# A change to a kernel

A Trainium2 kernel in Tile. Each change is traced through the code before it is run; then its result is given, and at the end why.

## The inputs

From the reference program:

~~~python
D_MODEL = 1024
BATCH = 1
SEQ = 512
DEPTH = 1
HEAD_DIM = 64
N_HEADS_FOX = 8
N_HEADS_DSA = 8
N_IDX_HEADS = 8
IDX_DIM = 64
TOPK_MAX = 256
Q_BLOCK = 128
N_BUCKETS = 32
MAX_DISTANCE = 128
D_FF = 2816
EPS = 1e-6
NEG_INF = -1e30
FOX_W = N_HEADS_FOX * HEAD_DIM
DSA_W = N_HEADS_DSA * HEAD_DIM
IDX_Q_W = N_IDX_HEADS * IDX_DIM
IN_SPLITS = (FOX_W, FOX_W, FOX_W, N_HEADS_FOX,
             DSA_W, HEAD_DIM, HEAD_DIM,
             IDX_Q_W, IDX_DIM, N_IDX_HEADS,
             D_MODEL, D_MODEL)
IN_WIDTH = 3 * FOX_W + N_HEADS_FOX + DSA_W + 2 * HEAD_DIM + IDX_Q_W + IDX_DIM + N_IDX_HEADS + 2 * D_MODEL
kernel_name = "hybrid_fox_dsa_macaron_gated"
_drawn_inputs = setup_inputs
def setup_inputs(seed: int = 0) -> dict:
    key = jax.random.key(seed)
    ks = jax.random.split(key, 24)
    f32 = jnp.float32
    def dense(k, fan_in, fan_out):
        return jax.random.normal(k, (fan_in, fan_out), f32) * fan_in ** -0.5
    def gain(k, n):
        return 1.0 + 0.02 * jax.random.normal(k, (n,), f32)
    return {
        "x": jax.random.normal(ks[0], (BATCH, SEQ, D_MODEL), f32),
        "ffn1_norm": gain(ks[1], D_MODEL),
        "ffn1_w_gate": dense(ks[2], D_MODEL, D_FF),
        "ffn1_w_up": dense(ks[3], D_MODEL, D_FF),
        "ffn1_w_down": dense(ks[4], D_FF, D_MODEL),
        "mix_norm": gain(ks[5], D_MODEL),
        "w_in": dense(ks[6], D_MODEL, IN_WIDTH),
        "b_forget": 1.0 + 0.1 * jax.random.normal(ks[7], (N_HEADS_FOX,), f32),
        "fox_q_norm": gain(ks[8], HEAD_DIM),
        "fox_k_norm": gain(ks[9], HEAD_DIM),
        "dsa_q_norm": gain(ks[10], HEAD_DIM),
        "dsa_k_norm": gain(ks[11], HEAD_DIM),
        "rel_bias": 0.5 * jax.random.normal(ks[12], (N_BUCKETS, N_HEADS_DSA), f32),
        "w_branch_a": dense(ks[13], FOX_W, D_MODEL),
        "w_branch_b": dense(ks[14], DSA_W, D_MODEL),
        "w_out": dense(ks[15], D_MODEL, D_MODEL),
        "ffn2_norm": gain(ks[16], D_MODEL),
        "ffn2_w_gate": dense(ks[17], D_MODEL, D_FF),
        "ffn2_w_up": dense(ks[18], D_MODEL, D_FF),
        "ffn2_w_down": dense(ks[19], D_FF, D_MODEL),
    }
def setup_inputs(seed=0):
    import zlib
    import numpy as np
    out = dict(_drawn_inputs(seed))
    spreads = {}
    factors = {'ffn1_norm': 4.753,
     'mix_norm': 4.041,
     'b_forget': 4.808,
     'fox_q_norm': 8.0,
     'fox_k_norm': 8.0,
     'dsa_q_norm': 8.0,
     'dsa_k_norm': 8.0,
     'ffn2_norm': 7.522,
     'rel_bias': 3.072}
    for name, (base, spread) in spreads.items():
        noise = np.random.default_rng([zlib.crc32(name.encode()), seed]).standard_normal(out[name].shape)
        drawn = base * np.exp(spread * noise) if base else spread * noise
        out[name] = __import__('jax').numpy.asarray(drawn.astype(out[name].dtype))
    for name, factor in factors.items():
        out[name] = (out[name] * factor).astype(out[name].dtype)
    return out
~~~

## The kernel

This version passes the check below. Parts that the changes do not touch are left out, as marked.

~~~python
from contextlib import ExitStack, nullcontext
from itertools import chain, cycle
import numpy as np
import concourse.bass as bass
import concourse.tile as tile
from concourse import mybir
from concourse.masks import make_identity
from concourse._compat import with_exitstack
F32 = mybir.dt.float32
F32R = mybir.dt.float32r
AF = mybir.ActivationFunctionType
OP = mybir.AluOpType
AX = mybir.AxisListType
PSUM = bass.MemoryType.PSUM
P = 128
T = 512
NT = T // P
D = 1024
KD = D // P
DFF = 2816
KF = DFF // P
FILL = (2.1, 2.3, 2.0, 2.0, 1.7, 1.7, 1.7, 1.7, 2.0, 2.0, 1.4, 1.5, 1.2, 1.2, 1.9, 2.3)
FILL_LAST = 0.8
FILL_IX = 0.5
TOPK_PRE, TOPK_BEAT = 1.3, 1
W_COLS, W_AT = 1088, 8
EARLY_GATES = 4
MM = 0.64
WARM = 9
H = 8
DH = 64
TOPK = 128
EPS = 1e-6
BIG = 1e30
S_W = 208
GA = ("g_ffn1", "g_mix", "g_ffn2")
GROUPS = ((0, 8), (8, 16), (16, 22))
PLAIN = {1: 6, 2: 0}
HT = T // 2
HK = KD // 2
@with_exitstack
def tile_hybrid_layer(ctx: ExitStack, tc: tile.TileContext, a: dict):
    nc = tc.nc
    V, S, G, PE = nc.vector, nc.scalar, nc.gpsimd, nc.tensor
    ctx.enter_context(tc.manual_schedule(engines={mybir.EngineType.PE}))
    const = ctx.enter_context(tc.tile_pool(name="const", bufs=1))
    xpool = ctx.enter_context(tc.tile_pool(name="xpool", bufs=1))
    wpool = ctx.enter_context(tc.tile_pool(name="wpool", bufs=3))
    tmp = ctx.enter_context(tc.tile_pool(name="tmp", bufs=6))
    small = ctx.enter_context(tc.tile_pool(name="small", bufs=4))
    psum = ctx.enter_context(tc.tile_pool(name="psum", bufs=1, space=PSUM))
    def acc_tile(name):
        return psum.tile([P, T], F32, tag="acc", bufs=3, name=name)
    def tmp_tile(name):
        return tmp.tile([P, T], F32, tag="t", name=name)
    ones = const.tile([P, P], F32, name="ones")
    G.memset(ones, 1.0)
    idle = psum.tile([P, T], F32, tag="pt", bufs=2, name="idle")
    for _ in range(WARM):
        PE.matmul(idle[:, 0:P], ones, ones, start=True, stop=True)
    ident = const.tile([P, P], F32, name="ident")
    make_identity(nc, ident)
    trin = const.tile([P, P], F32, name="trin")
# ... lines 64 to 66 left out
    cpos = const.tile([P, P], F32, name="cpos")
# ... lines 68 to 70 left out
    nhalf = const.tile([P, 8], F32, name="nhalf")
    G.memset(nhalf, -0.5)
    gains = const.tile([P, 3, KD], F32, name="gains")
    x = [const.tile([P, T], F32, name=f"x{d}") for d in range(KD)]
    hg = const.tile([P, 4], F32, name="hg")
    bf = const.tile([P, H], F32, name="bf")
    xh, xl = [None] * KD, [None] * KD
    def stream(i, dtype, name):
        return xpool.tile([P, 2 * T], dtype, tag=f"X{i}", name=name)
    ssq = [None]
    lo_eng, added = [V], []
    first = None
    raw_tags = cycle(("ra", "rb", "rc"))
    def raw_tile(tag):
        return wpool.tile([P, 1024], F32, tag=tag, bufs=1, name=tag)
    def split_w(raw, f=1024, at=0):
        wh, wl = (wpool.tile([P, W_COLS], F32R, tag=nm, name=nm)[:, at:at + 1024] for nm in ("wh", "wl"))
        S.copy(wh[:, :f], raw[:, :f])
        V.tensor_sub(wl[:, :f], raw[:, :f], wh[:, :f].bitcast(F32))
        return wh, wl
    def load_w(src, n, m, raw=None, at=0, by_dma=False):
        f = n * m
        if raw is None:
            raw = raw_tile(next(raw_tags))
        wh, wl = (wpool.tile([P, W_COLS], F32R, tag=nm, name=nm)[:, at:at + 1024] for nm in ("wh", "wl"))
        with tc.high_priority(offset=1 if first else 30):
            nc.sync.dma_start(raw[:, :f].rearrange("p (n m) -> p n m", n=n), src)
            S.copy(wh[:, :f], raw[:, :f])
            if by_dma:
                S.mul(wl[:, :f], wh[:, :f].bitcast(F32), -1.0)
                added.append(G.dma_start(wl[:, :f].rearrange("p (n m) -> p n m", n=n), src, accum_op=OP.add))
            else:
                lo_eng[0].tensor_sub(wl[:, :f], raw[:, :f], wh[:, :f].bitcast(F32))
        return (wh[:, :f].rearrange("p (n m) -> p n m", n=n),
                wl[:, :f].rearrange("p (n m) -> p n m", n=n))
    def mm3(out, lh, ll, rh, rl, start, stop, **more):
        PE.matmul(out, lh, rh, start=start, stop=False, **more)
        PE.matmul(out, lh, rl, start=False, stop=False, **more)
        PE.matmul(out, ll, rh, start=False, stop=stop, **more)
    def prep(d, gi):
        g = gains[:, gi, d:d + 1]
        if d % 2 == 0:
            for i, (part, nm) in enumerate(((xh, "xh"), (xl, "xl"))):
                t = stream(HK * i + d // 2, F32R, nm)
                part[d], part[d + 1] = t[:, :T], t[:, T:]
        S.mul(xh[d], x[d], g)
        V.scalar_tensor_tensor(xl[d], x[d], g, xh[d].bitcast(F32), op0=OP.mult, op1=OP.subtract)
    def square(d, pool=None):
        sq = (tmp.tile([P, T], F32, tag="ssq", bufs=1, name="ssq") if d == 0 else
              pool.tile([P, T], F32, name=f"sq{d}") if pool else tmp_tile("sq"))
        S.activation(sq, x[d], AF.Square)
        return sq
    def add_square(d, sq=None):
        sq = sq or square(d)
        if d == 0:
            ssq[0] = sq
        else:
            V.tensor_add(ssq[0], ssq[0], sq)
    def norm_stats():
        ps = psum.tile([P, T], F32, tag="pt", bufs=2, name="ps_ssq")
        for t in range(NT):
            PE.matmul(ps[:, t:t + 1], ssq[0][:, t * P:(t + 1) * P], ones[:, 0:1], start=True, stop=True)
        v = small.tile([P, NT], F32, tag="v", name="v")
        V.tensor_scalar(v, ps[:, 0:NT], 1.0 / D, EPS, op0=OP.mult, op1=OP.add)
        r = small.tile([P, NT], F32, tag="rstd", bufs=2, name="rstd")
        G.tensor_tensor(r, v, nhalf[:, 0:NT], op=OP.pow)
        yield r
        pb = psum.tile([P, T], F32, tag="pt", bufs=2, name="ps_rb")
        for t in range(NT):
            PE.transpose(pb[:, t * P:(t + 1) * P], r[:, t:t + 1].to_broadcast([P, P]), ident)
        rb = tmp.tile([P, T], F32, tag="rb", bufs=1, name="rb")
        V.tensor_copy(rb, pb)
        yield rb
    def split_to(parts, src, behind=None):
        h, l = parts
        S.copy(h, src)
        with tc.issue_after(behind.ins) if behind else nullcontext():
            V.tensor_sub(l, src, h.bitcast(F32))
    def fm_product(w, name, midway={}, ps=None):
        ps = acc_tile(name) if ps is None else ps
        for k in range(KD):
            mm3(ps, w[0][:, k], w[1][:, k], xh[k], xl[k], k == 0, k == KD - 1)
            if k in midway:
                midway[k]()
        return ps
    def merge_in(d, ps, neg, lows, parts):
        k, g = d % HK, gains[:, 2, d:d + 1]
        lo, hi = slice(0, HT), slice(HT, T)
        cast = done = None
        def behind(ins):
            return tc.issue_after(ins.ins) if ins else nullcontext()
        def scaled(h, l, cols):
            with behind(cast):
                S.mul(h, x[d][:, cols], g)
            with behind(done):
                V.scalar_tensor_tensor(l, x[d][:, cols], g, h.bitcast(F32), op0=OP.mult, op1=OP.subtract)
        if d < HK:
            V.tensor_add(x[d], ps, x[d])
            xn, ta = tmp_tile("xn"), tmp_tile("ta")
            S.mul(xn[:, hi], x[d][:, hi], g)
            scaled(*parts["b1"], lo)
            V.scalar_tensor_tensor(ta[:, lo], x[d][:, lo], g, xn[:, hi], op0=OP.mult, op1=OP.subtract)
            lows[k] = xn, ta
            add_square(d)
            return None
        (xn, ta), tb = lows[k], tmp_tile("tb")
        V.tensor_add(x[d][:, hi], ps[:, hi], x[d][:, hi])
        first = V.scalar_tensor_tensor(tb[:, lo], x[d][:, hi], neg, ta[:, lo], op0=OP.mult, op1=OP.subtract)
        with behind(first):
            V.tensor_add(x[d][:, lo], ps[:, lo], x[d][:, lo])
        h, l = parts["tb"]
        cast = S.copy(h[:, lo], tb[:, lo])
        V.scalar_tensor_tensor(ta[:, hi], x[d][:, hi], g, xn[:, hi], op0=OP.mult, op1=OP.subtract)
        done = V.tensor_sub(l[:, lo], tb[:, lo], h[:, lo].bitcast(F32))
        with behind(done):
            V.scalar_tensor_tensor(tb[:, hi], x[d][:, lo], neg, tb[:, lo], op0=OP.mult, op1=OP.subtract)
        split_to(parts["ta"], ta, done)
        split_to([z[:, hi] for z in parts["tb"]], tb[:, hi], done)
        scaled(*parts["b2"], slice(0, T))
        with behind(cast):
            sq = square(d)
        with behind(done):
            add_square(d, sq)
        return done
    def halves(pool):
        pool.tile([P, 8], F32, name="pad")
        return {nm: [pool.tile([P, HK * cols], F32R, name=nm + i).rearrange("p (k t) -> p k t", k=HK) for i in "hl"]
                for nm, cols in (("b1", HT), ("tb", T), ("ta", T), ("b2", T))}
    def ffn(n, nxt, parts=lambda d: [slice(0, T)], ops=None, behind=None):
        wg, wu, wp, wd = (a.get(f"w_{nm}{n}") for nm in ("gate", "up", "pair", "down"))
        merged = ops is not None
        plains = PLAIN[n]
        with ExitStack() as ffn_ctx:
            ap = ffn_ctx.enter_context(tc.tile_pool(name=f"ffn{n}", bufs=1))
            act = {}
            if merged:
                ap.tile([P, 56], F32, name="pad")
            else:
                ops = halves(ffn_ctx.enter_context(tc.tile_pool(name=f"halves{n}", bufs=1)))
            def part(nm, k):
                return [t[:, k] for t in ops[nm]]
            def act_tiles(f):
                q, lo = f // 2, next(lo for lo, hi in GROUPS if lo <= f < hi)
                j = q - lo // 2
                if q not in act:
                    act[q] = ([ap.tile([P, 2 * T], F32R, tag=f"a{j}{i}", name=f"a{i}") for i in "hl"]
                              if j < 3 else [stream(6 + i, F32R, "ax") for i in range(2)])
                return [t[:, f % 2 * T:f % 2 * T + T] for t in act[q]]
            def split_act(f, u, late):
                h, l = act_tiles(f)
                S.copy(h, u)
                if late:
                    S.mul(l, h.bitcast(F32), -1.0)
                    G.dma_start(l, u, accum_op=OP.add)
                else:
                    V.tensor_sub(l, u, h.bitcast(F32))
            def activate(f, pg, pu, rb):
                g = tmp_tile("g")
                V.tensor_mul(g, pg, rb)
                S.activation(g, g, AF.Silu)
                u = tmp_tile("u")
                V.tensor_mul(u, pu, rb)
                V.tensor_mul(u, u, g)
                split_act(f, u, 1 < f < plains)
            def combine(k):
                xn = ap.tile([P, 2 * T], F32, tag="rd", name="xn")
                lo, hi = xn[:, :T], xn[:, T:]
                for dst, d in ((lo, k), (hi, k + HK)):
                    V.scalar_tensor_tensor(dst, x[d], gains[:, 0, d:d + 1], rbs[0], op0=OP.mult, op1=OP.mult)
                split_to(part("b1", k), lo[:, :HT])
                yield
                ta, tb = tmp_tile("ta"), tmp_tile("tb")
                V.tensor_sub(ta[:, :HT], lo[:, :HT], lo[:, HT:])
                V.scalar_tensor_tensor(tb[:, :HT], ta[:, :HT], -1.0, hi[:, HT:], op0=OP.mult, op1=OP.subtract)
                V.tensor_sub(ta[:, HT:], hi[:, HT:], lo[:, HT:])
                V.scalar_tensor_tensor(tb[:, HT:], tb[:, :HT], -1.0, hi[:, :HT], op0=OP.mult, op1=OP.subtract)
                split_to(part("tb", k), tb)
# ... lines 248 to 250 left out
                yield
            def moving(nm, half):
                sl = slice(half * HT, half * HT + HT)
                return [t if nm == "b1" else t[:, :, sl] for t in ops[nm]]
# ... lines 255 to 260 left out
                def __init__(self, raw, loads, split, run, frees=""):
                    self.raw, self.loads, self.split, self.run, self.frees = raw, loads, split, run, frees
            free = {"ra", "rb", "rc", "re"} | ({"rd"} if merged else set())
            def plain(src, f, run):
                raw = {}
                def split():
                    return [t[:, :f * P].rearrange("p (n m) -> p n m", n=f) for t in split_w(raw["a"][0], f * P)]
                return Step(raw, [("a", f, src)], split, run, "a")
            pg = [None]
            def run_gate(f):
                def run(w):
                    spare = psum.tile([P, T], F32, tag="s", bufs=2, name="pg2") if (n, f) == (1, 2) else None
                    pg[0] = fm_product(w, "pg", ps=spare)
                return run
            def run_up(f):
                def run(w):
                    if f == 1:
                        pu = fm_product(w, "pu", mid, psum.tile([P, T], F32, tag="s", bufs=2, name="pu1"))
                        activate(0, *pair0, held[0])
                        rbs.append(held[0])
                    else:
                        pu = fm_product(w, "pu")
                    if f == 0:
                        pair0.extend((pg[0], pu))
                    else:
                        activate(f, pg[0], pu, rbs[0])
                return run
            def pair_steps(q, last):
                t, raw = {}, {}
                def view(ps):
                    return ps.rearrange("p (m t) -> p m t", m=2)
                def product(bank, w, b, start):
                    wh, wl = (z.rearrange("p (m k c) -> p m k c", m=2, k=HK) for z in w)
                    for m in range(2):
                        for k in range(HK):
                            mm3(bank[:, m * HT:(m + 1) * HT], wh[:, m, k], wl[:, m, k], b[0][:, k], b[1][:, k],
                                start and m == 0 and k == 0, m == 1 and k == HK - 1, skip_group_check=not start)
                def finish(f, gu):
                    if merged:
                        V.tensor_mul(gu[:, 0], gu[:, 0], held[0])
                    S.activation(gu[:, 0], gu[:, 0], AF.Silu)
                    V.tensor_mul(gu[:, 1], gu[:, 1], gu[:, 0])
                    split_act(f, gu[:, 1], not last)
                def gu_tile():
                    return stream(2 + next(gu_at), F32, "gu").rearrange("p (m t) -> p m t", m=2)
                def split_a():
                    t["s1"] = stream(0, F32, "s1")
                    V.tensor_add(t["s1"], raw["c"][0], raw["d"][0])
                    return split_w(raw["a"][0])
                def split_s2():
                    t["s2"] = stream(1, F32, "s2")
                    V.tensor_add(t["s2"], t["s1"], raw["a"][0])
                    w = split_w(t["s2"])
                    if merged:
                        G.dma_start(t["s2"], load["b"][2], accum_op=OP.add)
                    return w
                def split_s1():
                    with tc.issue_after(behind.ins) if merged and q == 0 else nullcontext():
                        return split_w(t["s1"])
                def split_s3():
                    V.tensor_add(raw["c"][0], raw["c"][0], raw["a"][0])
                    return split_w(raw["c"][0])
                def split_s4():
                    if merged:
                        return split_w(t["s2"])
                    V.tensor_add(t["s2"], t["s2"], raw["b"][0])
                    return split_w(t["s2"])
                def run_a(w):
                    t["A"] = acc_tile("pA")
                    product(t["A"], w, moving("b1", 0), True)
                    t["c1"] = tmp_tile("c1")
                    S.copy(t["c1"], t["A"])
                def run_s2(w):
                    t["B"] = acc_tile("pB")
                    product(t["B"], w, moving("tb", 0), True)
                    if merged and q == 0:
                        next(stats)
                    t["u2"] = tmp_tile("u2")
                    V.tensor_add(t["u2"], t["B"], t["c1"])
                def run_s1(w):
                    t["C"] = acc_tile("pC")
                    product(t["C"], w, moving("ta", 0), True)
                def run_s3(w):
                    product(t["B"], w, moving("ta", 1), False)
                    if merged and q == 0:
                        held.append(next(stats))
                        rbs.append(ap.tile([P, T], F32, name="rbh"))
                        S.mul(rbs[0], held[0], 0.5)
                    u3 = tmp_tile("u3")
                    V.tensor_add(u3, t["B"], t["c1"])
                    t["gu1"], t["gu2"] = gu_tile(), gu_tile()
                    V.scalar_tensor_tensor(t["gu2"][:, :, HT:], view(t["C"]), -1.0, view(u3), op0=OP.mult, op1=OP.subtract)
                def run_b(w):
                    product(t["A"], w, moving("b2", 0), False)
                    S.copy(t["gu1"][:, :, :HT], view(t["A"]))
                def run_d(w):
                    product(t["B"], w, moving("tb", 1), False)
                    V.scalar_tensor_tensor(t["gu2"][:, :, :HT], view(t["B"]), -1.0, view(t["c1"]), op0=OP.mult, op1=OP.subtract)
                    finish(2 * q + 1, t["gu2"])
                def run_s4(w):
                    product(t["C"], w, moving("b2", 1), False)
                    V.tensor_add(t["gu1"][:, :, HT:], view(t["C"]), view(t["u2"]))
                    finish(2 * q, t["gu1"])
                load = {z: (z, 0, wp[q - plains // 2, i]) for i, z in enumerate("abcd")}
                return [Step(raw, [load["c"], load["d"], load["a"]], split_a, run_a),
                        Step(raw, [], split_s2, run_s2),
                        Step(raw, [load["b"]], split_s1, run_s1),
                        Step(raw, [], split_s3, run_s3, "ac"),
                        Step(raw, [], lambda: split_w(raw["b"][0]), run_b, "b" if merged else ""),
                        Step(raw, [], lambda: split_w(raw["d"][0]), run_d, "d"),
                        Step(raw, [], split_s4, run_s4, "" if merged else "b")]
            def run_down(d, lo, hi, open_downs):
                order = [k for k in range(hi - lo - 2)] + [hi - lo - 1, hi - lo - 2]
                end = hi == KF
                def products(w, ps, ks, cols):
                    for k in ks:
                        h, l = act_tiles(lo + k)
                        mm3(ps, w[0][:, k], w[1][:, k], h[:, cols], l[:, cols], k == order[0], k == order[-1])
                def update(d, ps, cols):
                    if merged:
                        yd = tmp_tile("yd")[:, cols]
                        V.tensor_mul(yd, ps, rbs[0][:, cols])
                        V.tensor_add(x[d][:, cols], x[d][:, cols], yd)
                    else:
                        V.scalar_tensor_tensor(x[d][:, cols], ps, 0.5, x[d][:, cols], op0=OP.mult, op1=OP.add)
                    if end:
                        nxt(d, cols)
                def run(w):
                    if d < 2:
                        ps = acc_tile("pd")
                        products(w, ps, order[:-2], slice(0, T))
                        open_downs.append((d, w, ps))
                        if d == 1:
                            for e, w, ps in open_downs:
                                products(w, ps, order[-2:], slice(0, T))
                                update(e, ps, slice(0, T))
                        return
                    for cols in parts(d) if end else [slice(0, T)]:
                        ps = acc_tile("pd")[:, cols]
                        products(w, ps, order, cols)
                        update(d, ps, cols)
                return run
            steps = []
            gu_at = cycle(range(4))
            for lo, hi in GROUPS:
                for f in range(lo, min(hi, plains)):
                    if f or not first:
                        steps += [plain(wg[f], KD, run_gate(f)), plain(wu[f], KD, run_up(f))]
                for q in range(max(lo, plains) // 2, hi // 2):
                    steps += pair_steps(q, 2 * q + 2 == hi)
                open_downs = []
                steps += [plain(wd[d][:, lo:hi], hi - lo, run_down(d, lo, hi, open_downs)) for d in range(KD)]
                steps[1 - KD].ahead = 2
            if first:
                pg[0], pu = acc_tile("pg"), acc_tile("pu")
                for k in range(KD):
                    for ps, w in zip((pg[0], pu), first):
                        PE.matmul(ps, w[k][0], xh[k], start=k == 0, stop=False)
                        PE.matmul(ps, w[k][1], xh[k], start=False, stop=False)
                        PE.matmul(ps, w[k][0], xl[k], start=False, stop=k == KD - 1)
                first.clear()
                pair0.extend((pg[0], pu))
            queue = [(i, ld) for i, st in enumerate(steps) for ld in st.loads]
            ws, used = {}, [*(next(raw_tags) for _ in range(3)), "rd", "re"] if merged else []
            def load():
                i, (key, f, src) = queue.pop(0)
                tag = max(sorted(free), key=lambda z: used[::-1].index(z) if z in used else len(used))
                free.remove(tag)
                used.append(tag)
                t = ap.tile([P, 1024], F32, tag=tag, name=tag) if tag in ("rd", "re") else raw_tile(tag)
                steps[i].raw[key] = t, tag
                nc.sync.dma_start(t[:, :f * P].rearrange("p (n m) -> p n m", n=f) if f else t, src)
            def look_ahead(i):
                for j in range(i, min(i + steps[i].ahead, len(steps))):
                    if j not in ws:
                        while queue and queue[0][0] <= j:
                            load()
                        ws[j] = steps[j].split()
                        free.update(steps[j].raw[z][1] for z in steps[j].frees)
                while queue and queue[0][0] <= i + 6 and free:
                    load()
            for i, st in enumerate(steps):
                look_ahead(i)
                st.run(ws[i])
                if rbs and combos:
                    for _ in range(2):
                        if next(combos, "end") == "end":
                            combos = None
                            free.add("rd")
                            break
    first = [[], []]
    with tc.tile_pool(name="begin", bufs=1) as bp, tc.manual_schedule(
            engines={mybir.EngineType.SP, mybir.EngineType.Activation, mybir.EngineType.DVE}):
        squares = []
        S.dma_start(x[0], a["x"][:, 0, :])
        for d in range(KD):
            for dst, src, at in zip(first, ("w_gate1", "w_up1"), ({0: (0, 2), 2: (2, 8)}, {1: (0, 4), 4: (4, 8)})):
                if d in at:
                    lo, hi = at[d]
                    w = load_w(a[src][0][:, lo:hi], hi - lo, P, bp.tile([P, 1024], F32, name=f"raw{d}"))
                    dst += [(w[0][:, k], w[1][:, k]) for k in range(hi - lo)]
            if d:
                nc.sync.dma_start(x[d], a["x"][:, d, :])
            else:
                nc.sync.dma_start(gains, a["gains"])
            prep(d, 0)
            if d > 3:
                squares.append(square(d - 4, bp))
        squares += [square(d, bp) for d in range(4, KD)]
        for d in range(KD):
            add_square(d, squares[d])
    nc.sync.dma_start(hg, a["hgain"])
    nc.sync.dma_start(bf, a["bforget"])
    gq = const.tile([P, 2], F32, name="gq")
    V.tensor_scalar(gq, hg[:, 0:2], -0.125, None, op0=OP.mult)
    ffn(1, lambda d, cols: (prep(d, 1), add_square(d)))
    with ExitStack() as merge_ctx, ExitStack() as mix_ctx, ExitStack() as att_ctx:
        mp = mix_ctx.enter_context(tc.tile_pool(name="mix", bufs=1))
        at = att_ctx.enter_context(tc.tile_pool(name="att", bufs=1))
        lo_eng[0] = G
        norm = norm_stats()
        rt = rb = None
        tn, fv, iq, pA, ga, gb = {}, {}, [], [], [], []
        sg = at.tile([P, NT, S_W - 128], F32, name="sg")
        sd = [at.tile([P, NT, 2, DH], F32, tag="cb", bufs=2, name="sd") for _ in range(2)]
        dkh = at.tile([P, T], F32R, name="dkh")
        dkl = at.tile([P, T], F32R, name="dkl")
        dvv = at.tile([P, NT, P], F32R, name="dvv")
        cum = at.tile([P, NT, H], F32, name="cum")
        ncum = at.tile([P, NT, H], F32, name="ncum")
        dram = att_ctx.enter_context(tc.tile_pool(name="dram", bufs=1, space=bass.MemoryType.DRAM))
        cum_rows = dram.tile([H, T], F32, name="cum_rows")
        wi = at.tile([P, NT, H], F32, name="wi")
        sc = [None] + [at.tile([P, P * (i + 1)], F32, name=f"sc{i}") for i in range(1, NT)]
        marks = []
        def mark(ins, late):
            marks.append((prod.total + late, ins))
        def evac_split(ps, g, hi, lo):
            S.mul(hi, ps, g)
            mark(V.scalar_tensor_tensor(lo, ps, g, hi.bitcast(F32), op0=OP.mult, op1=OP.subtract), 1.0)
        def qk_scale(src, nh):
            sq = tmp_tile("sqh")
            S.activation(sq[:, :nh * DH], src, AF.Square)
            ss = small.tile([P, 8], F32, tag="ss", name="ss")
            V.tensor_reduce(ss[:, :nh], sq[:, :nh * DH].rearrange("p (h d) -> p h d", d=DH), axis=AX.X, op=OP.add)
            ins = V.tensor_scalar(ss[:, :nh], ss[:, :nh], 1.0 / DH, EPS, op0=OP.mult, op1=OP.add)
            mark(ins, 3.5)
            r = small.tile([P, 8], F32, tag="rh", name="rh")
            G.tensor_tensor(r[:, :nh], ss[:, :nh], nhalf[:, :nh], op=OP.pow)
            return r
        def transposed(cols, name):
            ps = psum.tile([P, T], F32, tag="pt", bufs=2, name=name)
            for t in range(NT):
                PE.transpose(ps[:, t * P:(t + 1) * P], cols(t), ident)
            return ps
        def stack_split(ps, nm):
            out = []
            for hf in range(2):
                own, oth = sides(hf)
                st = at.tile([P, T], F32R, tag=nm[hf], bufs=2, name="st")
                S.copy(st[own], ps[own])
                V.tensor_sub(st[oth], ps[own], st[own].bitcast(F32))
                out.append(st)
            return out
        def sides(hf):
            return slice(hf * DH, hf * DH + DH), slice(DH - hf * DH, P - hf * DH)
        def split_own(ps, g, own, hi, lo):
            S.mul(hi, ps[own], g[own])
            mark(V.scalar_tensor_tensor(lo, ps[own], g[own], hi.bitcast(F32), op0=OP.mult, op1=OP.subtract), 1.0)
        def stack_mm(out, st, k, i, n):
            b = slice(i * P, (i + 1) * P)
            PE.matmul(out[:, :n], st[:, b], k[0][:, :n], start=True, stop=False)
            PE.matmul(out[:, :n], st[:, b], k[1][:, :n], start=False, stop=True)
        def fm_proj(w, moving, kn, done):
            def run():
                ps = acc_tile("ps_f")
                wh, wl = w()
                for k in range(kn):
                    mm3(ps, wh[:, k], wl[:, k], moving[0][k], moving[1][k], k == 0, k == kn - 1)
                    if k < kn - 1:
                        yield MM
                done(ps)
                yield MM
            return run
        def tm_proj(ws, cols, done):
            def run():
                ps = [acc_tile("ps_t")[:, :2 * cols].rearrange("p (u c) -> p u c", u=2) for _ in range(2)]
                for c in range(2):
                    wh, wl = ws[c]()
                    for t in range(NT):
                        for kk in range(4):
                            k = 4 * c + kk
                            mm3(ps[t // 2][:, t % 2], xh[k][:, t * P:(t + 1) * P], xl[k][:, t * P:(t + 1) * P],
                                wh[:, kk], wl[:, kk], k == 0 and t % 2 == 0, k == KD - 1 and t % 2 == 1)
                            if (c, t, kk) != (1, 3, 3):
                                yield MM / 2
                done(ps)
                yield MM / 2
            return run
        chunks = []
        def weight(src, n, m, at=0, by_dma=False):
            me = len(chunks)
            chunks.append([(src, n, m, None, at, by_dma), None])
            def take():
                for c in chunks[me:me + 3]:
                    if c[1] is None:
                        c[1] = load_w(*c[0])
                return chunks[me][1]
            return take
        def small_done(ps):
            nonlocal rt
            rt = next(norm)
            for t in range(NT):
                p = ps[t // 2][:, t % 2]
                S.mul(sd[1][:, t], p[:, None, DH:2 * DH].to_broadcast([P, 2, DH]), rt[:, t:t + 1])
                S.mul(sg[:, t], p[:, 128:S_W], rt[:, t:t + 1])
                S.mul(sd[0][:, t], p[:, None, 0:DH].to_broadcast([P, 2, DH]), rt[:, t:t + 1])
                V.tensor_scalar(wi[:, t], sg[:, t, 72:80], rt[:, t:t + 1], DH ** -0.5 * H ** -0.5,
                                op0=OP.mult, op1=OP.mult)
        def iq_done(ps):
            iq.extend(stack_split(ps, ("qh", "ql") if len(iq) < 4 else ("ph", "pl")))
        def normed(key):
            def done(ps):
                out = []
                for b in range(2):
                    kn = mp.tile([P, T], F32, tag="tn", bufs=8, name="kn")
                    kv = kn.rearrange("p (u c) -> p u c", u=2)
                    for u in range(2):
                        S.mul(kv[:, u], ps[b][:, u], rt[:, 2 * b + u:2 * b + u + 1])
                    r = qk_scale(kn, H)
                    kh = kn.rearrange("p (h d) -> p h d", d=DH)
                    G.tensor_mul(kh, kh, r[:, :, None].to_broadcast([P, H, DH]))
                    out.append(kv)
                tn[key] = out
            return done
        def values(hf):
            def done(ps):
                for t in range(NT):
                    vt = mp.tile([P, 4, P], F32R, tag=f"r{2 * t + hf}", name="fv")
                    src = ps[t // 2][:, t % 2].rearrange("p (h d) -> p h d", d=DH)
                    S.mul(vt[:, :, 0:DH], src, rt[:, t:t + 1])
                    mark(V.scalar_tensor_tensor(vt[:, :, DH:P], src, rt[:, t:t + 1], vt[:, :, 0:DH].bitcast(F32),
                                                op0=OP.mult, op1=OP.subtract), 1.5)
                    fv[t, hf] = vt
            return done
        def keep_branch(ps):
            t = mp.tile([P, T], F32, tag=f"r{len(pA)}", name="pA")
            S.copy(t, ps)
            pA.append(t)
        def keep_gate(ps):
            g = mp.tile([P, T], F32, tag="tn", bufs=8, name="ga")
            V.tensor_mul(g, ps, rb)
            ga.append(g)
        def keep_gate_b(ps):
            g = mp.tile([P, T], F32, tag="kh" if len(gb) < 3 else "kl", bufs=3, name="gb")
            V.tensor_mul(g, ps, rb)
            gb.append(g)
        def tm256(name, n, done):
            return tm_proj([weight(a[name][n][:, 4 * c:4 * c + 4], 4, 256, W_AT, True) for c in range(2)], 256, done)
        oA = ([mp.tile([P, T], F32R, tag=f"oh{c}", name="oAh") for c in range(4)],
              [mp.tile([P, T], F32R, tag=f"ol{c}", name="oAl") for c in range(4)])
# ... lines 622 to 632 left out
            def __init__(self):
                self.at, self.gen, self.debt, self.total = 0, None, 0.0, 0.0
            def step(self):
                while self.at < len(units):
                    if self.gen is None:
                        self.gen = units[self.at]()
                    us = next(self.gen, None)
                    if us is not None:
                        self.total += us
                        return us
                    self.gen, self.at = None, self.at + 1
                return None
            def run(self, us, upto=None):
                self.debt += us
                while self.debt > 0 and self.at < (len(units) if upto is None else upto):
                    d = self.step()
                    if d is None:
                        break
                    self.debt -= d
                self.debt = min(self.debt, 0.0)
            def finish(self, upto):
                while self.at < upto:
                    self.step()
        prod = Products()
        prod.finish(2)
        rb = next(norm)
        ikh = mp.tile([P, T], F32R, tag="kh", bufs=3, name="ikh")
        ikl = mp.tile([P, T], F32R, tag="kl", bufs=3, name="ikl")
        prod.run(0.3 * MM)
        ps = transposed(lambda t: sd[1][:, t].rearrange("p a d -> p (a d)"), "ps_ik")
        S.copy(ikh, ps)
        V.tensor_sub(ikl, ps, ikh.bitcast(F32))
        def dsa_keys():
            for t in range(NT):
                r = qk_scale(sd[0][:, t, 0], 1)
                V.tensor_scalar(sd[0][:, t], sd[0][:, t], r[:, 0:1], None, op0=OP.mult)
                S.copy(dvv[:, t, 0:64], sg[:, t, 0:64])
                V.tensor_sub(dvv[:, t, 64:128], sg[:, t, 0:64], dvv[:, t, 0:64].bitcast(F32))
            yield
            evac_split(transposed(lambda t: sd[0][:, t].rearrange("p a d -> p (a d)"), "ps_dk"), hg[:, 3:4], dkh, dkl)
        def forget():
            z = small.tile([P, NT, H], F32, tag="z", bufs=1, name="z")
            V.tensor_add(z, sg[:, :, 64:72], bf[:, None, :].to_broadcast([P, NT, H]))
            na = small.tile([P, NT, H], F32, tag="na", bufs=1, name="na")
            V.scalar_tensor_tensor(na, z, -1.0, z, op0=OP.mult, op1=OP.min)
            e = small.tile([P, NT, H], F32, tag="e", bufs=1, name="e")
            S.activation(e, na, AF.Exp)
            u1 = small.tile([P, NT, H], F32, tag="u1", bufs=1, name="u1")
            V.tensor_scalar(u1, e, 1.0, None, op0=OP.add)
            ln = small.tile([P, NT, H], F32, tag="ln", bufs=1, name="ln")
            S.activation(ln, u1, AF.Ln)
            cr = small.tile([P, NT, H], F32, tag="cr", bufs=1, name="cr")
# ... lines 685 to 689 left out
            lf = small.tile([P, NT, H], F32, tag="lf", bufs=1, name="lf")
            V.scalar_tensor_tensor(lf, z, 0.0, ln, op0=OP.min, op1=OP.subtract)
            yield
            pc = psum.tile([P, T], F32, tag="s", bufs=2, name="pc")
# ... lines 694 to 699 left out
            ps = psum.tile([P, T], F32, tag="s", bufs=2, name="ps_ct")
# ... lines 701 to 705 left out
        def topk_steps():
            for r in range(TOPK // 8):
                for i in range(1, NT):
                    m8 = small.tile([P, 8], F32, tag="m8", bufs=6, name="m8")
                    V.max(m8, sc[i])
                    yield
                    V.match_replace(out=sc[i], in_to_replace=m8, in_values=sc[i], imm_value=-3e38)
                    yield
            for i in range(1, NT):
                V.tensor_scalar(sc[i], sc[i], -2e38, BIG, op0=OP.is_gt, op1=OP.mult)
                yield
# ... lines 717 to 719 left out
        def topk_run(n):
            nonlocal topk_debt
            topk_debt += n
            while marks and marks[0][0] <= prod.total:
                anchor[0] = marks.pop(0)[1]
            with tc.issue_after(anchor[0].ins) if anchor[0] else nullcontext():
                while topk_debt >= 1:
                    next(topk, 0)
                    topk_debt -= 1
        for h in range(H):
# ... lines 730 to 732 left out
            for i in range(1, NT):
                n = P * (i + 1)
                prod.run(FILL_IX)
                ps = psum.tile([P, T], F32, tag="s" if (h * 3 + i) % 2 else "pt", bufs=2, name="ps_ix")
# ... lines 737 to 748 left out
        def softmax_block(g, i, q, k, bias, pr, st):
            n = P * (i + 1)
            b = bias(i)
            ps = psum.tile([P, T], F32, tag="s", bufs=2, name="ps_qk")
            stack_mm(ps, q[g % 2], k[g % 2], i, n)
            p = at.tile([P, n], F32, tag=f"p{i}", bufs=2, name="p")
# ... lines 755 to 761 left out
        def flip(j, pr):
            pt = psum.tile([P, T], F32, tag="pt", bufs=2, name="pt")
            for i in range(j, NT):
                PE.transpose(pt[:, i * P:(i + 1) * P], pr[i][:, j * P:(j + 1) * P], ident)
            ph = at.tile([P, T], F32R, tag="ph", bufs=2, name="ph")
            pl = at.tile([P, T], F32R, tag="pl", bufs=2, name="pl")
            sl = slice(j * P, T)
            S.copy(ph[:, sl], pt[:, sl])
            V.tensor_sub(pl[:, sl], pt[:, sl], ph[:, sl].bitcast(F32))
            return ph, pl
        def weigh(po, j, vv, ph, pl):
            sl = slice(j * P, T)
            PE.matmul(po[:, sl], vv, ph[:, sl], start=(j == 0), stop=False)
            PE.matmul(po[:, sl], vv, pl[:, sl], start=False, stop=(j == NT - 1))
# ... lines 776 to 788 left out
        def columns(tiles, c, name):
            return transposed(lambda t: tiles[t // 2][:, t % 2, c * P:(c + 1) * P], name)
        def get_q(g):
            nm, c = ("fq", g // 2) if g < H else ("dq", g // 2 - 4)
            prod.finish({"fq0": 7, "fq1": 10, "dq0": 12, "dq1": 13}[f"{nm}{c // 2}"])
            gain = gq[:, 0:1] if g < H else gq[:, 1:2]
            ps = columns(tn[f"{nm}{c // 2}"], c % 2, "ps_q")
            out = [at.tile([P, T], F32R, tag=tag, bufs=2, name="st") for tag in ("qh", "ql")]
            for hf, st in enumerate(out):
                own, oth = sides(hf)
                split_own(ps, gain, own, st[own], st[oth])
            return out
        def get_k(g):
# ... lines 802 to 806 left out
            for hf in range(2):
                own, oth = sides(hf)
                k = [mp.tile([P, T], F32R, tag=tag, bufs=3, name=tag) for tag in ("kh", "kl")]
# ... lines 810 to 814 left out
        def get_bias(g):
            cb = at.tile([P, T], F32, tag="cb", bufs=2, name="cb")
            nc.sync.dma_start(cb, cum_rows[g:g + 1, :].to_broadcast([P, T]) if g < H else a["rel"][g - H])
            def bias(i):
                n = P * (i + 1)
                b = tmp_tile("b")
                if g < H:
                    with tc.issue_after(added[-2].ins) if g == 0 else nullcontext():
                        G.tensor_scalar(b[:, :n], cb[:, :n], 1.0, ncum[:, i, g:g + 1], op0=OP.mult, op1=OP.add)
                    G.affine_select(out=b[:, i * P:n], in_=b[:, i * P:n], compare_op=OP.is_ge, fill=BIG, base=0,
                                    pattern=[[-1, P]], channel_multiplier=1)
                else:
                    G.tensor_sub(b[:, :n], sc[i] if i else cpos, cb[:, T - n:T])
                return b[:, :n]
            return bias
        ahead = {}
# ... lines 831 to 846 left out
        def value_step(g, j):
            nonlocal flipped, po, oB
            new = (g, j, *flip(j, probs[g])) if g < 2 * H else None
            if flipped:
                fg, fj, ph, pl = flipped
                if fj == 0:
                    po = psum.tile([P, T], F32, tag="pv", name="po")
# ... lines 854 to 859 left out
                if fj == NT - 1:
                    if fg == H:
                        prod.finish(n_fox + EARLY_GATES + KD)
                        oB = ([mp.tile([P, T], F32R, tag=f"oh{c}", name="oBh") for c in range(4)],
                              [mp.tile([P, T], F32R, tag=f"ol{c}", name="oBl") for c in range(4)])
                    head_out(fg, po, oA if fg < H else oB)
            flipped = new
        def limit(g, s):
            return 13 if g < 6 else 13 + EARLY_GATES if 4 * g + s < 4 * 9 + 2 else len(units)
        for g in range(2 * H):
# ... lines 870 to 872 left out
            st = [small.tile([P, NT], F32, tag=nm, name=nm) for nm in ("mn", "rs")]
# ... lines 874 to 896 left out
        with tc.tile_pool(name="late", bufs=1, side="right") as lp:
            mh, ml = [], []
            for d in range(4, KD):
                ps = fm_product(load_w(a["w_gb"][d], KD, P), "ps_gb")
                g = (mp.tile([P, T], F32, tag="kl", bufs=3, name="gb") if d < 6 else
                     lp.tile([P, T], F32, name=f"gb{d}"))
                V.tensor_mul(g, ps, rb)
                gb.append(g)
            for d in range(KD):
                sa = lp.tile([P, T], F32, tag="sa", bufs=2, name="sa")
                S.activation(sa, ga[d], AF.Sigmoid)
                V.tensor_mul(pA[d], pA[d], sa)
            for d in range(KD):
# ... lines 910 to 917 left out
                mh.append(lp.tile([P, T], F32R, name=f"mh{d}"))
                ml.append(lp.tile([P, T], F32R, name=f"ml{d}"))
# ... lines 920 to 922 left out
            ops = halves(merge_ctx.enter_context(tc.tile_pool(name="halves2", bufs=1)))
            gneg = lp.tile([P, KD], F32, name="gneg")
# ... lines 925 to 932 left out
            lp.tile([P, 24], F32, name="pad")
        ffn(2, lambda d, cols: nc.sync.dma_start(a["y"][:, d, cols], x[d][:, cols]),
            lambda d: [slice(0, T)] if d < KD - 1 else [slice(0, T // 2), slice(T // 2, T)], ops, last)
def _fm(w):
    k, n = w.shape
    return w.reshape(k // P, P, n // P, P).transpose(2, 1, 0, 3)
def _tm(w):
    k, n = w.shape
    return w.reshape(k // P, P, n).transpose(1, 0, 2)
def _tm256(w):
    k, n = w.shape
    return w.reshape(k // P, P, n // 256, 256).transpose(2, 1, 0, 3)
def _bucket(rel):
    rel = np.asarray(rel)
    me = 16
    relf = np.maximum(rel, 1).astype(np.float32)
    large = me + (np.log(relf / np.float32(me)) / np.float32(np.log(8.0)) * np.float32(16)).astype(np.int32)
    return np.where(rel < me, rel, np.minimum(large, 31))
# ... lines 951 to 980 left out
def kernel(**inputs):
# ... lines 982 to 987 left out
    for name, arr in lay.items():
        arrays[f"in_{name}_dram"] = arr
        aps[name] = nc.dram_tensor(f"in_{name}_dram", arr.shape, mybir.dt.from_np(arr.dtype), kind="ExternalInput").ap()
    aps["y"] = nc.dram_tensor("out_0_dram", (P, KD, T), F32, kind="ExternalOutput").ap()
# ... lines 992 to 997 left out
~~~

## The check

Each version is built for the chip and then run in the instruction-level simulator with its race detector on. The run must end, and the outputs must be finite and agree with the reference within bounds. A version can fail by a data race, a semaphore race, a deadlock, NaN or inf, wrong values, a read of memory that it has not written, or a refusal by the build. The simulator fills memory that was never written with NaN and refuses most reads of bytes that still belong to an earlier tile. Tile gives a tile its slot at its first write; tiles of one tag take their slots in the order in which the code first writes them, while other ready work may be reordered; a deadlock over slots is found when the kernel is built. The race detector takes semaphore waits and drains, with what follows from them, as order. Queue order serves between TensorE's matmuls and transposes, except in the row-tile case below; on another engine it does not order a compute instruction's write after an earlier compute instruction's read, whatever the distance. It also counts as data races, when nothing orders them, two engines on one PSUM bank and 32-partition quadrant, reads included; two matmuls from different row tiles of one tiling mode into one bank and quadrant; and two Pool instructions in which different Q7 cores both read or both write the same 16 partitions, the cores being counted from each operand's start partition. A wait on an engine's compute instruction covers its earlier compute instructions. Most reads of SBUF or PSUM bytes last written under another tensor's name are refused, padding included.

## Change 1, to the kernel above

~~~diff
--- before.py
+++ after.py
@@ -26,7 +26,7 @@
 W_COLS, W_AT = 1088, 8
 EARLY_GATES = 4
 MM = 0.64
-WARM = 9
+WARM = 7
 H = 8
 DH = 64
 TOPK = 128
@@ -113,11 +113,14 @@
             for i, (part, nm) in enumerate(((xh, "xh"), (xl, "xl"))):
                 t = stream(HK * i + d // 2, F32R, nm)
                 part[d], part[d + 1] = t[:, :T], t[:, T:]
-        S.mul(xh[d], x[d], g)
+        if first and d == 0:
+            V.tensor_scalar(xh[d], x[d], g, None, op0=OP.mult)
+        else:
+            S.mul(xh[d], x[d], g)
+        yield
         V.scalar_tensor_tensor(xl[d], x[d], g, xh[d].bitcast(F32), op0=OP.mult, op1=OP.subtract)
-    def square(d, pool=None):
-        sq = (tmp.tile([P, T], F32, tag="ssq", bufs=1, name="ssq") if d == 0 else
-              pool.tile([P, T], F32, name=f"sq{d}") if pool else tmp_tile("sq"))
+    def square(d):
+        sq = tmp.tile([P, T], F32, tag="ssq", bufs=1, name="ssq") if d == 0 else tmp_tile("sq")
         S.activation(sq, x[d], AF.Square)
         return sq
     def add_square(d, sq=None):
@@ -413,12 +416,15 @@
                 steps[1 - KD].ahead = 2
             if first:
                 pg[0], pu = acc_tile("pg"), acc_tile("pu")
-                for k in range(KD):
-                    for ps, w in zip((pg[0], pu), first):
-                        PE.matmul(ps, w[k][0], xh[k], start=k == 0, stop=False)
-                        PE.matmul(ps, w[k][1], xh[k], start=False, stop=False)
-                        PE.matmul(ps, w[k][0], xl[k], start=False, stop=k == KD - 1)
-                first.clear()
+                for ks in ((0, 1), (2, 3), (4, 5), (6, 7)):
+                    for k in ks:
+                        for ps, w in zip((pg[0], pu), first):
+                            PE.matmul(ps, w[k][0], xh[k], start=k == 0, stop=False)
+                        for ps, w in zip((pg[0], pu), first):
+                            PE.matmul(ps, w[k][1], xh[k], start=False, stop=False)
+                    for k in ks:
+                        for ps, w in zip((pg[0], pu), first):
+                            PE.matmul(ps, w[k][0], xl[k], start=False, stop=k == KD - 1)
                 pair0.extend((pg[0], pu))
             queue = [(i, ld) for i, st in enumerate(steps) for ld in st.loads]
             ws, used = {}, [*(next(raw_tags) for _ in range(3)), "rd", "re"] if merged else []
@@ -430,15 +436,23 @@
                 t = ap.tile([P, 1024], F32, tag=tag, name=tag) if tag in ("rd", "re") else raw_tile(tag)
                 steps[i].raw[key] = t, tag
                 nc.sync.dma_start(t[:, :f * P].rearrange("p (n m) -> p n m", n=f) if f else t, src)
-            def look_ahead(i):
-                for j in range(i, min(i + steps[i].ahead, len(steps))):
+            def look_ahead(i, ahead=None):
+                for j in range(i, min(i + (ahead or steps[i].ahead), len(steps))):
                     if j not in ws:
                         while queue and queue[0][0] <= j:
                             load()
                         ws[j] = steps[j].split()
                         free.update(steps[j].raw[z][1] for z in steps[j].frees)
-                while queue and queue[0][0] <= i + 6 and free:
+                while not ahead and queue and queue[0][0] <= i + 6 and free:
                     load()
+            if first:
+                first.clear()
+                with tc.manual_schedule(engines={mybir.EngineType.SP, mybir.EngineType.Activation,
+                                                 mybir.EngineType.DVE}):
+                    add_square(0)
+                    look_ahead(0, 2)
+                    for d in range(1, KD):
+                        add_square(d)
             for i, st in enumerate(steps):
                 look_ahead(i)
                 st.run(ws[i])
@@ -451,29 +465,54 @@
     first = [[], []]
     with tc.tile_pool(name="begin", bufs=1) as bp, tc.manual_schedule(
             engines={mybir.EngineType.SP, mybir.EngineType.Activation, mybir.EngineType.DVE}):
-        squares = []
-        S.dma_start(x[0], a["x"][:, 0, :])
-        for d in range(KD):
-            for dst, src, at in zip(first, ("w_gate1", "w_up1"), ({0: (0, 2), 2: (2, 8)}, {1: (0, 4), 4: (4, 8)})):
-                if d in at:
-                    lo, hi = at[d]
-                    w = load_w(a[src][0][:, lo:hi], hi - lo, P, bp.tile([P, 1024], F32, name=f"raw{d}"))
-                    dst += [(w[0][:, k], w[1][:, k]) for k in range(hi - lo)]
-            if d:
-                nc.sync.dma_start(x[d], a["x"][:, d, :])
-            else:
-                nc.sync.dma_start(gains, a["gains"])
-            prep(d, 0)
-            if d > 3:
-                squares.append(square(d - 4, bp))
-        squares += [square(d, bp) for d in range(4, KD)]
-        for d in range(KD):
-            add_square(d, squares[d])
+        raws = {}
+        def fetch(src, lo, hi, eng=nc.sync):
+            raws[src, lo] = raw = bp.tile([P, 1024], F32, name=f"raw{lo}")[:, :(hi - lo) * P]
+            eng.dma_start(raw.rearrange("p (n m) -> p n m", m=P), a[src][0][:, lo:hi])
+        def fetch_x(d, eng=nc.sync):
+            eng.dma_start(x[d], a["x"][:, d, :])
+        def split_both(lo):
+            for src in ("w_gate1", "w_up1"):
+                parts = [wpool.tile([P, W_COLS], F32R, tag=nm, name=nm)[:, :raws[src, lo].shape[1]] for nm in ("wh", "wl")]
+                S.copy(parts[0], raws[src, lo])
+                raws[src, lo] = raws[src, lo], parts
+            yield
+            for dst, src in zip(first, ("w_gate1", "w_up1")):
+                raw, (wh, wl) = raws[src, lo]
+                V.tensor_sub(wl, raw, wh.bitcast(F32))
+                dst += [(wh[:, at:at + P], wl[:, at:at + P]) for at in range(0, wh.shape[1], P)]
+            yield
+        fetch_x(0, S)
+        fetch("w_gate1", 0, 2)
+        fetch("w_up1", 0, 2, S)
+        nc.sync.dma_start(gains, a["gains"])
+        fetch_x(1)
+        for src in ("w_gate1", "w_up1"):
+            fetch(src, 2, 4)
+        for d in (2, 3):
+            fetch_x(d)
+        for src in ("w_gate1", "w_up1"):
+            fetch(src, 4, 8)
+        for d in range(4, KD):
+            fetch_x(d)
+        both, prepped = {lo: split_both(lo) for lo in (0, 2, 4)}, [prep(d, 0) for d in range(KD)]
+        next(both[0])
+        next(prepped[0])
+        next(both[0])
+        next(prepped[1])
+        for d in (0, 1):
+            next(prepped[d], 0)
+        for lo, ds in ((2, (2, 3)), (4, (4, 5, 6, 7))):
+            for _ in range(2):
+                next(both[lo])
+            for d in ds:
+                for _ in range(2):
+                    next(prepped[d], 0)
     nc.sync.dma_start(hg, a["hgain"])
     nc.sync.dma_start(bf, a["bforget"])
     gq = const.tile([P, 2], F32, name="gq")
     V.tensor_scalar(gq, hg[:, 0:2], -0.125, None, op0=OP.mult)
-    ffn(1, lambda d, cols: (prep(d, 1), add_square(d)))
+    ffn(1, lambda d, cols: (list(prep(d, 1)), add_square(d)))
     with ExitStack() as merge_ctx, ExitStack() as mix_ctx, ExitStack() as att_ctx:
         mp = mix_ctx.enter_context(tc.tile_pool(name="mix", bufs=1))
         at = att_ctx.enter_context(tc.tile_pool(name="att", bufs=1))
~~~

### Trace

1. The diff, in order.
- `WARM` goes from 9 to 7: fewer dummy matmuls into `idle` (PSUM tag "pt").
- `prep` becomes a generator with a `yield` between the xh write and the xl write. For d == 0 with `first` non-empty, VectorE writes xh[0].
- `square` loses `pool`; only tags "ssq" and "t" remain.
- The opening matmuls run in k pairs on two "acc" banks.
- `look_ahead` gains `ahead`. `first.clear()` moves below the queue setup, and the squares and the first two splits run under a manual schedule.
- The opening block is rewritten: `fetch`, `fetch_x` and `split_both`, with raw tiles `raw{lo}` in pool "begin" (bufs=1) and six wh/wl pairs in `wpool` (bufs=3). Some DMAs go on the ACT queue.
- The ffn(1) lambda wraps `prep` in `list`.

2. WARM. `idle` is never read, and each trip has start=True. Seven trips write what nine wrote. Closed.

3. Does every generator reach its xl line? For d=0, the first `next` writes xh[0], and `next(prepped[0], 0)` in the `(0, 1)` loop writes xl[0]. d=1 is alike. For d=2..7, two `next(…, 0)` calls run both halves. `list(prep(d, 1))` exhausts the later ones. The tile made at even d feeds d+1: `next(prepped[0])` precedes `next(prepped[1])`, and the others go in ascending order. Every xh and xl is written before its matmul is traced.

4. The flag `first`. `[[], []]` is a list of length 2, so it is true, and xh[0] comes from `V.tensor_scalar(xh[d], x[d], g, None, op0=OP.mult)`. That is SBUF in and out with a [P,1] scalar, which VectorE accepts. xl[0] is x*g minus that rounded value, so the sum is the same. The steps list is built before `first.clear()`, so `if f or not first` still leaves out f=0. After the clear, prep(0, 1) takes the S.mul branch. Closed by the place of `first.clear()`.

5. Opening matmuls. The weight entries are `wh[:, at:at+P]`: widths 256, 256 and 512 give 2+2+4 = 8 entries per source. For k=0 start is true once per bank (pg, pu), before any other product there. For k=7 stop is true only on the xl product. In between, each k adds wh·xh, wl·xh and wh·xl. The two groups sit in separate acc slots, so neither clears the other's written-bits. All 24 products per bank are present.

6. wh/wl slots, three per tag. Writing order is gate0, up0, gate2, up2, gate4, up4, then the two splits of steps 0 and 1.
- up2 needs gate0 released, that is, the PE pair (0,1). That needs xh0, xl0, xh1 and xl1, which are all traced before `both[2]`.
- gate4 needs up0, the same pair.
- up4 needs gate2, the pair (2,3). That needs up2's split and xl2, xl3, traced before `both[4]`.
- The step 0 split needs up2 released, also pair (2,3).
- The step 1 split needs gate4 released: pairs (4,5) and (6,7), whose inputs precede it on ACT and DVE.
There is no cycle over these slots.

7. The squares. `add_square(0)` writes tag "ssq". For d=1..7 each takes a tag "t" slot (six of them) and is consumed by the next `V.tensor_add`. The eighth sum exists before `norm_stats` can be advanced by the runs. Where `mid` and `stats` are made is left out, but they are driven by later runs. `look_ahead(0, 2)` fills ws[0] and ws[1], and `if j not in ws` keeps the later call from repeating them. With `not ahead` false no further load happens there, and the loop's own call loads the rest.

8. Raw tiles. The line is `raws[src, lo] = raw = bp.tile([P, 1024], F32, name=f"raw{lo}")[:, :(hi - lo) * P]`, in the pool opened with `bufs=1`. The calls give:
- ("w_gate1", 0): raw0
- ("w_up1", 0): raw0
- ("w_gate1", 2) and ("w_up1", 2): raw2 twice
- ("w_gate1", 4) and ("w_up1", 4): raw4 twice
The dictionary keys differ, but the names do not. No `tag` is passed. Does the name decide the slot? A tile without `tag=` or `offset=` takes its name as tag. The passing code bears on this: `x = [const.tile([P, T], F32, name=f"x{d}") ...]` makes eight tiles live together in a bufs=1 pool, from one line and under one variable, so the variable alone cannot be the tag and the given name separates them. The old names in "begin" were raw0, raw1, raw2 and raw4, all distinct. So gate and up of each chunk now share one slot.

9. What does sharing do for lo=0? The order of tracing is:
- `fetch("w_gate1", 0, 2)` on SP: the first write of the gate raw0 takes the only slot.
- `fetch("w_up1", 0, 2, S)`: a DMA on ACT, the first write of the second raw0. It needs the first raw0 released, after all its accessors.
- The accessors of the first raw0 are the SP DMA, `S.copy(parts[0], raws[src, lo])` on ACT and `V.tensor_sub(wl, raw, ...)` on DVE.
The S.copy is traced in `next(both[0])`, after all the fetches. The block runs under `tc.manual_schedule` with Activation, DVE and SP listed, so ACT keeps the written order: x[0] DMA, up raw0 DMA, then S.copy of gate. The DMA waits for the release, the release waits for S.copy, and S.copy stands behind the DMA on the same engine. A DMA's semaphore wait sits on the issuing sequencer, as the Trainium skill's page "DMA: Bandwidth & Descriptors" states, so ACT cannot pass it. That is a cycle.

10. Does lo=2 repeat it? The second raw2 DMA is on SP, behind the first. It waits for S.copy and V.tensor_sub of gate2, which follow xh[1], xl[0] and xl[1] on ACT and DVE. Those need gains and x[1], both fetched earlier on SP. `split_both(2)`, however, issues S.copy of gate first and V.tensor_sub of gate only after S.copy of up. DVE is a different engine from ACT, but the `wh` of up is copied from raw2 of up, whose DMA waits for DVE's sub of gate. That sub is first in the DVE order and needs only gate's S.copy, so this one can proceed. The same holds for lo=4. Only lo=0 closes a cycle; here its second DMA stands on ACT ahead of the S.copy it waits for.

11. Space in "begin". Previously it held four raws of 4 KiB and seven squares of 2 KiB, 30 KiB in all. Even six separate raws would be 24 KiB, so the pool does not grow.

12. Weighing. Generators, flags, matmul groups, wh/wl slots, squares and space all close. What remains is the raw0 slot: with the tag taken from the name, the ACT-queue DMA of w_up1 waits for an ACT copy that comes after it, on every schedule, since that engine's order is fixed. The build would be expected to find this while handing out slots, before any value is computed. The doubt left is whether an untagged tile takes its tag from its name; were each call its own slot, nothing else found here would fail. The forecast is a deadlock over the slot of raw0.

Verdict before the run: it deadlocks (chance of passing: 20 in 100).

### Result

The version deadlocked.

~~~text
DeadlockException: Deadlock detected!
Tile raw0_119 (needed by I-120, InstDMACopy from kernel.py::471) is waiting for a slot of tag 'raw0' (without tag= or offset=, a tile's tag is its name) of pool 'begin' (bufs=1); all of that tag's slots are held by raw0_117.
Tile raw2_125 (needed by I-126, InstDMACopy from kernel.py::471) is waiting for a slot of tag 'raw2' (without tag= or offset=, a tile's tag is its name) of pool 'begin' (bufs=1); all of that tag's slots are held by raw2_123.
Tile ra_302 (needed by I-303, InstDMACopy from kernel.py::438) is waiting for a slot of tag 'ra' (without tag= or offset=, a tile's tag is its name) of pool 'wpool' (bufs=1); all of that tag's slots are held by ra_260.
Tile rb_304 (needed by I-305, InstDMACopy from kernel.py::438) is waiting for a slot of tag 'rb' (without tag= or offset=, a tile's tag is its name) of pool 'wpool' (bufs=1); all of that tag's slots are held by rb_266.
Tile rc_306 (needed by I-307, InstDMACopy from kernel.py::438) is waiting for a slot of tag 'rc' (without tag= or offset=, a tile's tag is its name) of pool 'wpool' (bufs=1); all of that tag's slots are held by rc_294.
If the tiles on a line above must be live at the same time, raise bufs= for their tag or give some of them another tag.
  line 1031, in kernel: with tile.TileContext(nc, schedule_with_timeline_sim=True) as tc:
~~~

## Trying a fix

Steps 8 and 9 found this: raw0_119, the w_up1 load on the ACT queue, waits for raw0_117, the w_gate1 tile sharing its name-derived tag. raw2_125 behind raw2_123 and ra, rb, rc are stalled behind it. Names must include src; raw2 and raw4 are cured by the same line.

~~~diff
--- before.py
+++ after.py
@@ -468,5 +468,5 @@
         raws = {}
         def fetch(src, lo, hi, eng=nc.sync):
-            raws[src, lo] = raw = bp.tile([P, 1024], F32, name=f"raw{lo}")[:, :(hi - lo) * P]
+            raws[src, lo] = raw = bp.tile([P, 1024], F32, name=f"raw_{src}_{lo}")[:, :(hi - lo) * P]
             eng.dma_start(raw.rearrange("p (n m) -> p n m", m=P), a[src][0][:, lo:hi])
         def fetch_x(d, eng=nc.sync):
~~~

Six names give six slots, each written once, so no opening DMA waits for a copy behind it on ACT. The pool holds six tiles of 4 KiB, 24 KiB, against 30 KiB in the passing version. The wh and wl slots wait only for matmuls whose inputs come earlier on ACT and DVE. The remaining risk is a second fault hidden by this one, in the new manual block around the squares or in left-out lines. Chance of passing: 86 in 100.

The patched version passed the check.

The run confirms that six names remove the wait and that the forecast's feared second fault did not appear; the patched version was not run on a chip. The patch cures the fault and gives up nothing: the ACT-queue load stays. The try's "raw2 and raw4 are cured" says too much: their shared slots closed no cycle of their own, and the message does not list raw4. The same line gives each of those tiles a slot of its own. One reading is too narrow: "The wh and wl slots wait only for matmuls". A wh slot waits also for the `V.tensor_sub` that reads it.

## Why change 1 failed

The rule that decides is the message's own: without `tag=` or `offset=`, a tile's tag is its name. With `bufs=1`, a second tile of that name gets its slot only when every reader of the first is done. Here one of them, the `S.copy` of the gate tile, stands on ACT, in an order that `manual_schedule` fixes, behind the DMA that asks for the slot; the other, the `V.tensor_sub`, needs that copy's result. Before the change, each raw tile in "begin" had a name of its own.

On a chip. The build stops while the instructions are being ordered, so no program exists and nothing reaches a chip.

The trace in hindsight. Right cause. Steps 8 and 9 decided it. Step 7 is loose in "The eighth sum exists": the total of eight squares is one stored square, from `add_square(0)`, and seven adds, from d = 1 to 7. The message settles the doubt left in step 12, and also lists raw2, which step 10 held free of a cycle of its own; the written order supports that, since the reader of its first tile waits behind the stuck DMA on ACT. The patched version shows that the wh/wl slots of step 6 do not deadlock. Step 7 leaned on left-out lines for `mid` and `stats`. No second fault showed.

To carry over. When loads move into a helper that names its tiles, list the names over all calls against `bufs`, since without `tag=` or `offset=` a tile's tag is its name. Where more tiles share a name than `bufs` allows, check whether the write that needs a freed slot stands, on an engine kept in written order, ahead of a read that frees it or of something that such a read needs.
